# A change to a kernel

A Trainium2 kernel in Tile for eight cores. Each change is traced through the code before it is run; then its result is given, and at the end why.

## The inputs

From the reference program:

~~~python
D_MODEL = 1024
BATCH = 1
SEQ = 1024
DEPTH = 2
GRID_W = 64
NUM_MIXERS = 2
HEAD_DIM = 64
MIX_WIDTH = D_MODEL
A_HEADS = MIX_WIDTH // HEAD_DIM
A_WIN_ROWS = 8
A_WIN_COLS = 16
B_Q_HEADS = MIX_WIDTH // HEAD_DIM
B_KV_HEADS = 4
B_QBLK = 128
ROPE_THETA = 10000.0
ROPE_SECTION = HEAD_DIM // 2
PLE_DIM = 256
NORM_EPS = 1e-6
kernel_name = "hybrid_natten_gqa_axial_rope_encoder"
_drawn_inputs = setup_float32
def setup_float32(seed: int = 0) -> dict:
    key = jax.random.key(0)
    ks = jax.random.split(key, 16)
    n_a = (DEPTH + NUM_MIXERS - 1) // NUM_MIXERS
    n_b = DEPTH // NUM_MIXERS
    kv_w = B_KV_HEADS * HEAD_DIM
    b_in_w = 2 * MIX_WIDTH + 2 * kv_w
    nrm = lambda k, shape, fan: jax.random.normal(k, shape, jnp.float32) * (fan ** -0.5)
    gain = lambda k, shape: 1.0 + 0.05 * jax.random.normal(k, shape, jnp.float32)
    return {
        "x": jax.random.normal(ks[0], (BATCH, SEQ, D_MODEL), jnp.float32),
        "p": jax.random.normal(ks[1], (DEPTH, BATCH, SEQ, PLE_DIM), jnp.float32),
        "norm_g": gain(ks[2], (DEPTH, D_MODEL)),
        "a_w_in": nrm(ks[3], (n_a, D_MODEL, 4 * MIX_WIDTH), D_MODEL),
        "a_rpb": 0.1 * jax.random.normal(ks[4], (n_a, A_HEADS, 2 * A_WIN_ROWS - 1, 2 * A_WIN_COLS - 1), jnp.float32),
        "a_w_out": nrm(ks[5], (n_a, MIX_WIDTH, D_MODEL), MIX_WIDTH),
        "b_w_in": nrm(ks[6], (n_b, D_MODEL, b_in_w), D_MODEL),
        "b_q_norm": gain(ks[7], (n_b, HEAD_DIM)),
        "b_k_norm": gain(ks[8], (n_b, HEAD_DIM)),
        "b_w_out": nrm(ks[9], (n_b, MIX_WIDTH, D_MODEL), MIX_WIDTH),
        "ple_norm_g": gain(ks[10], (DEPTH, D_MODEL)),
        "ple_w_gate": nrm(ks[11], (DEPTH, D_MODEL, D_MODEL), D_MODEL),
        "ple_w_proj": nrm(ks[12], (DEPTH, PLE_DIM, D_MODEL), PLE_DIM),
        "final_norm_g": gain(ks[13], (D_MODEL,)),
    }
def setup_float32(seed=0):
    import zlib
    import numpy as np
    out = dict(_drawn_inputs(seed))
    spreads = {}
    factors = {'norm_g': 7.064, 'a_rpb': 8.0, 'b_q_norm': 8.0, 'b_k_norm': 8.0, 'ple_norm_g': 122.44}
    for name, (base, spread) in spreads.items():
        noise = np.random.default_rng([zlib.crc32(name.encode()), seed]).standard_normal(out[name].shape)
        drawn = base * np.exp(spread * noise) if base else spread * noise
        out[name] = __import__('jax').numpy.asarray(drawn.astype(out[name].dtype))
    for name, factor in factors.items():
        out[name] = (out[name] * factor).astype(out[name].dtype)
    return out
def setup_inputs():
    return {k: jnp.asarray(v).astype(jnp.bfloat16) for k, v in setup_float32(0).items()}
~~~

## The kernel

This version passes the check below.

~~~python
import numpy as np
import ml_dtypes
from concourse import mybir, bass
from concourse.libnrt import logical_to_physical_core_id, get_dma_mask_from_physical, CoreAddress
F32 = mybir.dt.float32
F32R = mybir.dt.float32r
F16 = mybir.dt.float16
BF16 = mybir.dt.bfloat16
ALU = mybir.AluOpType
ACT = mybir.ActivationFunctionType
AX = mybir.AxisListType
EPS = 1e-6
G8 = [list(range(8))]
NEG = 30000.0
def input_shard_spec():
    return {}
def to_rank0(arm):
    me = logical_to_physical_core_id(arm.logical, arm.node_id_4)
    ph = logical_to_physical_core_id(arm.logical - arm.logical % 8, arm.node_id_4)
    ca = CoreAddress.from_physical(ph)
    return ca.pnc, ca.rid, get_dma_mask_from_physical(me, ph)
def host_tables():
    t = np.arange(1024)
    row = (t // 64).astype(np.float32)
    col = (t % 64).astype(np.float32)
    inv = (10000.0 ** (-np.arange(16, dtype=np.float32) * 2.0 / 32)).astype(np.float32)
    ar, ac = row[:, None] * inv, col[:, None] * inv
    c = np.concatenate([np.cos(ar), np.cos(ar), np.cos(ac), np.cos(ac)], 1)
    s = np.concatenate([-np.sin(ar), np.sin(ar), -np.sin(ac), np.sin(ac)], 1)
    rope = np.concatenate([c, s], 1).astype(np.float32)
    qc = np.arange(64)
    cs = np.clip(qc - 8, 0, 48)
    kc = np.arange(64)
    cm = ((kc[None, :] >= cs[:, None]) & (kc[None, :] < cs[:, None] + 16)).astype(np.float32)
    cm = np.concatenate([cm, cm], 0)
    eye = np.eye(128)
    flip = np.kron(np.eye(2), np.eye(64)[::-1])
    consts = np.concatenate([eye, flip, cm, (cm - 1.0) * NEG], 1).astype(ml_dtypes.bfloat16)
    return rope, consts
def kernel(tc, ins, outs):
    nc = tc.nc
    out = outs[0]
    x = ins["x"][0]
    rope_np, consts_np = host_tables()
    rope_d = nc.inline_tensor(rope_np)
    consts_d = nc.inline_tensor(consts_np)
    rpb_pad = nc.dram_tensor("rpb_pad", [1088], BF16)
    pid = nc.partition_id()
    own = bass.ds(pid * 128, 128)
    def pool(name, **kw):
        c = tc.sbuf_pool(name=name, bufs=1, **kw)
        return c, c.__enter__()
    wpc, wp = pool("wts")
    def ppool(name):
        c = tc.psum_pool(name=name, bufs=1)
        return c, c.__enter__()
    def bank(pl, tag, bufs, dt=F32, nb=1):
        return pl.tile([128, nb * 2048 // (4 if dt in (F32, F32R) else 2)], dt, name="pt_" + tag, tag=tag, bufs=bufs)
    def half(n):
        return slice(n * 512, (n + 1) * 512)
    cst = wp.tile([128, 384], BF16, name="cst")
    nc.scalar.dma_start(out=cst[:], in_=consts_d[:, :])
    idb, flip, cm01, cmneg = cst[:, 0:128], cst[:, 128:256], cst[:, 256:320], cst[:, 320:384]
    idh = wp.tile([128, 128], F16, name="idh")
    id32 = wp.tile([128, 128], F32, name="id32")
    mhalf = wp.tile([128, 16], F32, name="mhalf")
    nc.gpsimd.memset(mhalf[:], -0.5)
    aqc, aq = pool("aq", side="right")
    qT = aq.tile([128, 1024], F32R, name="qT")
    kT = aq.tile([128, 1024], F32R, name="kT")
    V = aq.tile([128, 8, 2, 65], F16, name="V")
    nc.gpsimd.memset(V[:, :, :, 64:65], 1.0)
    G = aq.tile([128, 8, 128], F32, name="G")
    Bt = aq.tile([128, 2, 24 * 64], BF16, name="Bt")
    ogT = aq.tile([128, 8, 128], F16, name="ogT")
    rstd = wp.tile([128, 8], F32, name="rstd")
    hrstd = wp.tile([128, 8], F32, name="hrstd")
    ogr = wp.tile([128, 8, 128], F16, name="ogr")
    pac, pa = pool("pa")
    p1c, p1 = ppool("psA")
    x_sb = pa.tile([128, 8, 1024], BF16, name="x_sb")
    wb = pa.tile([128, 8, 4, 128], BF16, name="wb")
    wr = pa.tile([128, 8, 4, 128], F32R, name="wr")
    hT = pa.tile([128, 8, 1024], F32R, name="hT")
    def ld_x(t, e):
        e.dma_start(out=x_sb[:, t, :], in_=x[t * 128:(t + 1) * 128, :])
    def ld_w(s):
        nc.sync.dma_start(out=wb[:, :, s, :], in_=ins["a_w_in"][0].rearrange("(k p) n -> p k n", p=128)[:, :, bass.ds(pid * 128 + s * 1024, 128)])
    gts = wp.tile([128, 4, 8], BF16, name="gts")
    def ld_g(i, g_):
        nc.scalar.dma_start(out=gts[:, i, :], in_=g_.rearrange("(k p) -> p k", p=128), allow_slow_non_contiguous=True)
    ld_x(0, nc.scalar)
    ld_g(0, ins["norm_g"][0])
    ld_x(1, nc.scalar)
    ld_w(0)
    ld_w(1)
    for t in range(2, 8):
        ld_x(t, nc.sync)
    ld_w(2)
    ld_w(3)
    gA = wp.tile([128, 8], F32, name="gA")
    nc.gpsimd.tensor_copy(gA[:], gts[:, 0, :])
    nc.gpsimd.tensor_copy(idh[:], idb)
    nc.gpsimd.tensor_copy(id32[:], idb)
    flat = ins["a_rpb"][0].rearrange("h a b -> h (a b)")
    nc.sync.dma_start(out=rpb_pad[64:64 + 930].rearrange("(h c) -> h c", h=2), in_=flat[bass.ds(pid * 2, 2), :])
    nc.sync.dma_start(out=rpb_pad[0:64], in_=flat[0, 0:64])
    nc.sync.dma_start(out=rpb_pad[994:1088], in_=flat[0, 0:94])
    xo = wp.tile([128, 1024], BF16, name="xo")
    nc.sync.dma_start(out=xo[:], in_=x[own, :])
    Ur = pa.tile([128, 2, 14, 64], BF16, name="Ur")
    for h in range(2):
        for qr in range(2):
            base = 64 + 465 * h + (-6 - qr + 7) * 31 + 15 - 63
            nc.sync.dma_start(out=Ur[qr * 64:qr * 64 + 64, h], in_=bass.AP(rpb_pad, base, [[1, 64], [31, 14], [1, 64]]))
    wout = wp.tile([128, 8, 1024], BF16, name="wout", tag="wo")
    wpj, po, wg = [], [], []
    def load_ple(i):
        wpj.append(wp.tile([128, 2, 1024], BF16, name="wpj%d" % i))
        po.append(wp.tile([128, 256], BF16, name="po%d" % i))
        nc.sync.dma_start(out=wpj[i][:], in_=ins["ple_w_proj"][i].rearrange("(k p) n -> p k n", p=128))
        nc.sync.dma_start(out=po[i][:], in_=ins["p"][i, 0][own, :])
    def load_wg(i, tag):
        wg.append(wp.tile([128, 8, 1024], BF16, name="wg%d" % i, tag=tag))
        nc.sync.dma_start(out=wg[i][:], in_=ins["ple_w_gate"][i].rearrange("(k p) n -> p k n", p=128))
    load_ple(0)
    nc.sync.dma_start(out=wout[:], in_=ins["a_w_out"][0].rearrange("(k p) n -> p k n", p=128))
    for i, g_ in enumerate([ins["ple_norm_g"][0], ins["norm_g"][1], ins["ple_norm_g"][1]]):
        nc.sync.dma_start(out=gts[:, i + 1, :], in_=g_.rearrange("(k p) -> p k", p=128), allow_slow_non_contiguous=True)
    load_wg(0, "wg")
    tab = wp.tile([128, 128], F32, name="tab")
    nc.sync.dma_start(out=tab[:], in_=rope_d[own, :])
    qkg = wp.tile([128, 2, 64], BF16, name="qkg")
    nc.sync.dma_start(out=qkg[:, 0], in_=ins["b_q_norm"][0].partition_broadcast(128))
    nc.sync.dma_start(out=qkg[:, 1], in_=ins["b_k_norm"][0].partition_broadcast(128))
    gfin = wp.tile([128, 1024], BF16, name="gfin")
    nc.sync.dma_start(out=gfin[:], in_=ins["final_norm_g"][:].partition_broadcast(128))
    msc = tc.manual_schedule(engines={mybir.EngineType.PE, mybir.EngineType.Activation, mybir.EngineType.DVE})
    msc.__enter__()
    ss = pa.tile([128, 8], F32, name="ss")
    def x_tile(t):
        for kh in range(2):
            pt = bank(p1, "tp", 2, BF16)
            for j in range(4):
                nc.tensor.transpose(pt[:, j * 128:(j + 1) * 128], x_sb[:, t, (kh * 4 + j) * 128:(kh * 4 + j + 1) * 128], idb)
            dst = hT[:, kh * 4:kh * 4 + 4, t * 128:(t + 1) * 128]
            src = pt[:, 0:512].rearrange("p (a b) -> p a b", b=128)
            if kh == 0:
                nc.vector.tensor_copy(dst, src)
            else:
                nc.scalar.copy(dst, src)
    def ssq_tile(t):
        junk = pa.tile([128, 1024], BF16, name="junk", tag="junk%d" % (t % 2), bufs=1)
        if t % 2 == 0:
            nc.scalar.activation(out=junk[:], in_=x_sb[:, t, :], func=ACT.Square, accum_out=ss[:, t:t + 1])
        else:
            nc.vector.tensor_tensor_reduce(out=junk[:], in0=x_sb[:, t, :], in1=x_sb[:, t, :], scale=1.0, scalar=0.0,
                                           op0=ALU.mult, op1=ALU.add, accum_out=ss[:, t:t + 1])
    def wscale(k, s0, e):
        if e == 0:
            nc.vector.tensor_scalar(wr[:, k, s0:s0 + 2, :], wb[:, k, s0:s0 + 2, :], gA[:, k:k + 1], None, op0=ALU.mult)
        elif e == 1:
            nc.scalar.activation(out=wr[:, k, s0:s0 + 2, :], in_=wb[:, k, s0:s0 + 2, :], func=ACT.Copy, scale=gA[:, k:k + 1])
        else:
            nc.gpsimd.tensor_scalar(wr[:, k, s0:s0 + 2, :], wb[:, k, s0:s0 + 2, :], gA[:, k:k + 1], None, op0=ALU.mult)
    Rbc = pa.tile([128, 1024], F32, name="Rbc")
    pqk = {}
    def proj_qk(s, n):
        pq = bank(p1, "pq", 4)
        for k in range(8):
            nc.tensor.matmul(pq[:], lhsT=wr[:, k, s, :], rhs=hT[:, k, half(n)], start=(k == 0), stop=(k == 7))
        pqk[s, n] = pq
    def rbc(n):
        rb = bank(p1, "sm", 2)
        for t in range(4):
            tt = n * 4 + t
            nc.tensor.matmul(rb[:, t * 128:(t + 1) * 128], lhsT=rstd[:, tt:tt + 1].broadcast_to([128, 128]), rhs=id32[:], start=True, stop=True)
        nc.scalar.copy(Rbc[:, half(n)], rb[:])
    def evac_qk(s, n):
        nc.vector.scalar_tensor_tensor(out=(qT, kT)[s][:, half(n)], in0=pqk[s, n][:], scalar=(0.125, 1.0)[s],
                                       in1=Rbc[:, half(n)], op0=ALU.mult, op1=ALU.mult)
    for t in range(4):
        x_tile(t)
    for k in range(4):
        wscale(k, 0, 0)
        wscale(k + 4, 0, 1)
    for t in range(4, 8):
        x_tile(t)
    for t in range(8):
        ssq_tile(t)
    tmp = wp.tile([128, 8], F32, name="rtmp")
    for k in range(8):
        wscale(k, 2, 2 if k < 4 else (k % 2))
    nc.gpsimd.tensor_scalar(tmp[:], ss[:], 1.0 / 1024, EPS, op0=ALU.mult, op1=ALU.add)
    nc.gpsimd.tensor_tensor(out=rstd[:], in0=tmp[:], in1=mhalf[:, 0:8], op=ALU.pow)
    nc.gpsimd.tensor_scalar(hrstd[:], rstd[:], 0.5, None, op0=ALU.mult)
    for n in range(2):
        for s_ in range(2):
            proj_qk(s_, n)
    rbc(0)
    rbc(1)
    for n in range(2):
        for s_ in range(2):
            evac_qk(s_, n)
    def bias_tile(h):
        ur = Ur[:, h].rearrange("p a b -> p (a b)")
        be = Bt[:, h, 0:896].rearrange("p (a b) -> p a b", b=64)
        for n in range(2):
            up = bank(p1, "tp", 2)
            nc.tensor.matmul(up[:, 0:448], lhsT=flip, rhs=ur[:, n * 448:(n + 1) * 448], start=True, stop=True)
            nc.vector.tensor_tensor(out=be[:, n * 7:n * 7 + 7], in0=up[:, 0:448].rearrange("p (a b) -> p a b", b=64),
                                    in1=cm01.unsqueeze(1).broadcast_to([128, 7, 64]), op=ALU.mult)
        nc.gpsimd.tensor_tensor(out=be, in0=be, in1=cmneg.unsqueeze(1).broadcast_to([128, 14, 64]), op=ALU.add)
        nc.gpsimd.tensor_copy(Bt[:, h, 896:1536], Bt[:, h, 128:768])
        nc.gpsimd.memset(Bt[0:64, h, 896 + 512:1536], -NEG)
        nc.gpsimd.memset(Bt[64:128, h, 896:896 + 64], -NEG)
        nc.gpsimd.memset(Bt[64:128, h, 1536 - 64:1536], -NEG)
    def vg(t):
        pv = bank(p1, "sm", 2)
        for k in range(8):
            nc.tensor.matmul(pv[:, 0:256], lhsT=hT[:, k, t * 128:(t + 1) * 128], rhs=wr[:, k, 2:4, :].rearrange("p a b -> p (a b)"), start=(k == 0), stop=(k == 7))
        nc.vector.tensor_scalar(V[:, t, :, 0:64], pv[:, 0:128].rearrange("p (h d) -> p h d", d=64), rstd[:, t:t + 1], None, op0=ALU.mult)
        th = aq.tile([128, 128], F32, name="th", tag="th", bufs=8)
        gs = aq.tile([128, 128], F32, name="gs", tag="gs", bufs=8)
        nc.scalar.activation(out=th[:], in_=pv[:, 128:256], func=ACT.Tanh, scale=hrstd[:, t:t + 1])
        nc.scalar.activation(out=gs[:], in_=pv[:, 128:256], func=ACT.Copy, scale=hrstd[:, t:t + 1])
        nc.gpsimd.tensor_tensor(out=th[:], in0=th[:], in1=gs[:], op=ALU.mult)
        nc.gpsimd.tensor_tensor(out=G[:, t, :], in0=th[:], in1=gs[:], op=ALU.add)
    vg(0)
    vg(1)
    bias_tile(0)
    vg(2)
    vg(3)
    bias_tile(1)
    for t in range(4, 8):
        vg(t)
    def ple_pre(i, al):
        tp = al(BF16)
        pT = wp.tile([128, 2, 128], BF16, name="pT%d" % i)
        for k in range(2):
            nc.tensor.transpose(tp[:, k * 128:(k + 1) * 128], po[i][:, k * 128:(k + 1) * 128], idb)
        nc.scalar.copy(pT[:].rearrange("p a b -> p (a b)"), tp[:, 0:256])
        hp = wp.tile([128, 1024], F32, name="hp%d" % i, tag="hp")
        for n in range(2):
            pp = al(F32)
            for k in range(2):
                nc.tensor.matmul(pp[:], lhsT=pT[:, k, :], rhs=wpj[i][:, k, half(n)], start=(k == 0), stop=(k == 1))
            nc.scalar.mul(hp[:, half(n)], pp[:], 0.5)
        return hp
    hp0 = ple_pre(0, lambda dt: bank(p1, "pq", 4, dt))
    p1c.__exit__(None, None, None)
    pac.__exit__(None, None, None)
    bwc, bw = pool("bw")
    win = bw.tile([128, 8, 2560], BF16, name="win")
    kTa = bw.tile([128, 8, 4, 128], F16, name="kTa")
    Va = bw.tile([128, 8, 4, 65], F16, name="Va")
    Vl = bw.tile([128, 4, 65], F16, name="Vl")
    Mz = bw.tile([128, 16, 65], BF16, name="Mz")
    qTa = bw.tile([128, 16, 128], F16, name="qTa")
    wsrc = ins["b_w_in"][0].rearrange("(k p) n -> p k n", p=128)
    load_ple(1)
    for c0, c1 in ((1024, 1536), (0, 1024), (1536, 2560)):
        nc.sync.dma_start(out=win[:, :, c0:c1], in_=wsrc[:, :, c0:c1])
    wbo = wp.tile([128, 8, 1024], BF16, name="wbo")
    nc.sync.dma_start(out=wbo[:], in_=ins["b_w_out"][0].rearrange("(k p) n -> p k n", p=128))
    load_wg(1, "wo")
    CG, SG = [], []
    for i, sc in ((0, 0.125), (1, 1.0)):
        cg = wp.tile([128, 64], F32, name="cg%d" % i)
        sg = wp.tile([128, 2, 2, 16], F32, name="sg%d" % i)
        nc.gpsimd.tensor_tensor(out=cg[:], in0=tab[:, 0:64], in1=qkg[:, i], op=ALU.mult)
        gv = qkg[:, i].rearrange("p (s u f) -> p s u f", s=2, u=2)
        tv = tab[:, 64:128].rearrange("p (s u f) -> p s u f", s=2, u=2)
        for u in range(2):
            nc.gpsimd.tensor_tensor(out=sg[:, :, u], in0=tv[:, :, u], in1=gv[:, :, 1 - u], op=ALU.mult)
        if sc != 1.0:
            nc.gpsimd.tensor_scalar(cg[:], cg[:], sc, None, op0=ALU.mult)
            nc.gpsimd.tensor_scalar(sg[:], sg[:], sc, None, op0=ALU.mult)
        CG.append(cg)
        SG.append(sg)
    nc.gpsimd.memset(kTa[64:128], 0.0)
    nc.gpsimd.memset(kTa[64:65], 1.0)
    nc.gpsimd.memset(qTa[64:128], 0.0)
    nc.gpsimd.memset(Vl[:, :, 64:65], 1.0)
    nc.gpsimd.memset(Mz[:], 0.0)
    aac, aa = pool("aa", side="right")
    p2c_, pA = ppool("psB")
    def geom(b):
        if b < 2:
            return 0, 512
        if b >= 6:
            return 512, 512
        return (2 * b - 4) * 64, 640
    U = {}
    def a_S(b):
        ks, nk = geom(b)
        S = [bank(pA, "S", 3, nb=2), bank(pA, "S", 3, nb=2)]
        for o, n in ((0, 512), (512, nk - 512)):
            if n:
                for h in range(2):
                    nc.tensor.matmul(S[h][:, o:o + n], lhsT=qT[64 * h:64 * h + 64, b * 128:(b + 1) * 128],
                                     rhs=kT[64 * h:64 * h + 64, ks + o:ks + o + n], start=True, stop=True)
        U[b] = dict(S=S, rs=aa.tile([128, 2], F32, name="rs", tag="rs", bufs=3),
                    mx=aa.tile([128, 2], F32, name="mx", tag="mx", bufs=3), PT={}, P={})
    def a_soft(b, h):
        ks, nk = geom(b)
        u = U[b]
        if nk == 512:
            off = (ks // 64 - 2 * b + 6) * 64
            bias = Bt[:, h, off:off + 512]
        else:
            bias = Bt[:, h, 896:1536]
        Sn = aa.tile([128, 640], F32, name="Sn", tag="Sn", bufs=3)
        nc.vector.tensor_tensor_reduce(out=Sn[:, 0:nk], in0=u["S"][h][:, 0:nk], in1=bias, scale=-1.0, scalar=3.0e38,
                                       op0=ALU.add, op1=ALU.min, accum_out=u["mx"][:, h:h + 1])
        P = aa.tile([128, 640], F16, name="P", tag="P", bufs=3)
        nc.scalar.activation(out=P[:, 0:nk], in_=Sn[:, 0:nk], func=ACT.Exp, scale=-1.0, bias=u["mx"][:, h:h + 1])
        u["P"][h] = P
    def a_T(b, h):
        ks, nk = geom(b)
        u = U[b]
        ptp = bank(pA, "ptp", 1, F16)
        for c in range(nk // 128):
            nc.tensor.transpose(ptp[:, c * 128:(c + 1) * 128], u["P"][h][:, c * 128:(c + 1) * 128], idh[:])
        PT = aa.tile([128, 640], F16, name="PT", tag="PT", bufs=3)
        if h == 0:
            nc.vector.tensor_copy(PT[:, 0:nk], ptp[:, 0:nk])
        else:
            nc.scalar.copy(PT[:, 0:nk], ptp[:, 0:nk])
        u["PT"][h] = PT
    pob = bank(pA, "po", 1)
    potb = pob[:].bitcast(F16)
    def a_AV(b, h):
        ks, nk = geom(b)
        u = U[b]
        nch = nk // 128
        base = (b % 2) * 132
        for c in range(nch):
            nc.tensor.matmul(pob[:, base + h * 65:base + (h + 1) * 65], lhsT=u["PT"][h][:, c * 128:(c + 1) * 128], rhs=V[:, ks // 128 + c, h, :],
                             start=(c == 0), stop=(c == nch - 1))
    def a_og(b):
        u = U[b]
        base = (b % 2) * 132
        pv = pob[:, base:base + 130].rearrange("p (h d) -> p h d", d=65)
        nc.vector.reciprocal(u["rs"][:].unsqueeze(2), pv[:, :, 64:65])
        rG = aa.tile([128, 2, 64], F32, name="rG", tag="rG", bufs=3)
        nc.gpsimd.tensor_tensor(out=rG[:], in0=G[:, b, :].rearrange("p (h d) -> p h d", d=64), in1=u["rs"][:].unsqueeze(2).broadcast_to([128, 2, 64]), op=ALU.mult)
        og = aa.tile([128, 128], F16, name="og", tag="og", bufs=3)
        nc.vector.tensor_tensor(out=og[:].rearrange("p (h d) -> p h d", d=64), in0=pv[:, :, 0:64], in1=rG[:], op=ALU.mult)
        u["og"] = og
    def a_ogT(b):
        og = U[b]["og"]
        tb = 544 + (b % 2) * 128
        nc.tensor.transpose(potb[:, tb:tb + 128], og[:], idh[:])
        nc.scalar.copy(ogT[:, b, :], potb[:, tb:tb + 128])
    a_S(0)
    for i in range(18):
        if i < 16:
            a_soft(i // 2, i % 2)
        if 0 <= i - 1 < 16:
            a_T((i - 1) // 2, (i - 1) % 2)
        if i % 2 == 0 and i // 2 + 1 < 8:
            a_S(i // 2 + 1)
        if 0 <= i - 2 < 16:
            a_AV((i - 2) // 2, (i - 2) % 2)
        if i >= 4 and i % 2 == 0:
            a_og((i - 4) // 2)
        if i >= 5 and i % 2 == 1:
            a_ogT((i - 5) // 2)
    a_og(7)
    a_ogT(7)
    with tc.collective(replica_groups=G8, shared_outs=[ogr[:]], sems=1) as cc:
        n = cc.remote_dma_broadcast_einops(ogr[:], ogT[:], remote_sem=cc.sems[0], rearrange="R p S f -> S p R f")
        cc.wait_inc(cc.sems[0], n, acquire=[ogr[:]])
    p2c_.__exit__(None, None, None)
    aac.__exit__(None, None, None)
    aqc.__exit__(None, None, None)
    p2c, p2 = pool("p2", side="right")
    p3c, p3 = ppool("psC")
    def pS():
        return bank(p3, "S", 2, nb=2)
    def pst(dt=F32):
        return bank(p3, "st", 3, dt)
    xh0 = p2.tile([128, 1024], F32, name="xh0", tag="xh")
    nc.gpsimd.tensor_tensor(out=xh0[:], in0=xo[:], in1=hp0[:], op=ALU.add)
    def gain_T(src, gi, dst, k0, nk):
        tp = pst(F16)
        for j in range(nk):
            nc.tensor.transpose(tp[:, j * 128:(j + 1) * 128], src[:, (k0 + j) * 128:(k0 + j + 1) * 128], idh[:])
        nc.vector.tensor_tensor(out=dst[:, k0:k0 + nk, :], in0=tp[:, 0:nk * 128].rearrange("p (a b) -> p a b", b=128),
                                in1=gts[:, gi, k0:k0 + nk].unsqueeze(2).broadcast_to([128, nk, 128]), op=ALU.mult)
    def acc(py, lT, w, c0, ks):
        for k in ks:
            nc.tensor.matmul(py, lhsT=lT[:, k, :], rhs=w[:, k, c0:c0 + 512], start=(k == 0), stop=(k == 7))
    def sq_acc(src, s2, j, sl):
        jk = p2.tile([128, 512], BF16, name="jk", tag="jk", bufs=1)
        nc.scalar.activation(out=jk[:, 0:sl.stop - sl.start], in_=src[:, sl], func=ACT.Square, accum_out=s2[:, j:j + 1])
    def mean_eps(s2, nm, n):
        s1 = p2.tile([128, 4], F32, name=nm + "s1")
        a_ = s1[:, 0:1]
        nc.gpsimd.tensor_tensor(out=a_, in0=s2[:, 0:1], in1=s2[:, 1:2], op=ALU.add)
        for j in range(2, n):
            nc.gpsimd.tensor_tensor(out=a_, in0=a_, in1=s2[:, j:j + 1], op=ALU.add)
        nc.gpsimd.tensor_scalar(a_, a_, 1.0 / 1024, EPS, op0=ALU.mult, op1=ALU.add)
        return a_
    def rsq(src, nm, mulby=None):
        r = p2.tile([128, 1], F32, name=nm + "r")
        nc.gpsimd.tensor_tensor(out=r[:], in0=src, in1=mhalf[:, 0:1], op=ALU.pow)
        if mulby is not None:
            nc.gpsimd.tensor_scalar(r[:], r[:], mulby, None, op0=ALU.mult)
        return r
    PIECES = ((0, 512), (512, 256), (768, 256))
    def out_and_ple(i, lT, w, xres, hp, xh, nm, fin):
        x1h = p2.tile([128, 1024], F16, name="x1h", tag="xh16", bufs=2)
        xp = p2.tile([128, 1024], F32, name="xp", tag="xp")
        hTp = p2.tile([128, 8, 128], F16, name="hTp", tag="hT16", bufs=2)
        s2 = p2.tile([128, 2], F32, name=nm + "s2")
        py, pg = pS(), pS()
        gi = 1 + 2 * i
        acc(py[:, half(0)], lT, w, 0, range(8))
        nc.vector.tensor_tensor(out=x1h[:, half(0)], in0=py[:, half(0)], in1=xres[:, half(0)], op=ALU.add)
        sq_acc(x1h, s2, 0, half(0))
        acc(py[:, half(1)], lT, w, 512, range(4))
        gain_T(x1h, gi, hTp, 0, 4)
        acc(py[:, half(1)], lT, w, 512, range(4, 8))
        nc.vector.tensor_tensor(out=x1h[:, half(1)], in0=py[:, half(1)], in1=xres[:, half(1)], op=ALU.add)
        sq_acc(x1h, s2, 1, half(1))
        acc(pg[:, half(0)], hTp, wg[i], 0, range(4))
        gain_T(x1h, gi, hTp, 4, 4)
        acc(pg[:, half(1)], hTp, wg[i], 512, range(4))
        nc.vector.tensor_tensor(out=xp[:], in0=py[:], in1=xh[:], op=ALU.add)
        hr = rsq(mean_eps(s2, nm, 2), nm, 0.5)
        for n in range(2):
            acc(pg[:, half(n)], hTp, wg[i], n * 512, range(4, 8))
        for j, (c0, cw) in enumerate(PIECES):
            sl = slice(c0, c0 + cw)
            t_ = p2.tile([128, 512], F32, name="t_ple", tag="t_ple", bufs=3)
            nc.scalar.activation(out=t_[:, 0:cw], in_=pg[:, sl], func=ACT.Tanh, scale=hr[:])
            nc.vector.tensor_tensor(out=t_[:, 0:cw], in0=t_[:, 0:cw], in1=hp[:, sl], op=ALU.mult)
            fin(j, sl, t_[:, 0:cw], xp)
    x2h = p2.tile([128, 1024], F16, name="x2h", tag="xh16", bufs=2)
    x2 = p2.tile([128, 1024], F32, name="x2")
    hT2 = p2.tile([128, 8, 128], F16, name="hT2", tag="hT16", bufs=2)
    s2b = p2.tile([128, 4], F32, name="s2b")
    pkv = bank(p3, "o", 1)
    pq = [None]
    def fin0(j, sl, u, xp):
        nc.vector.tensor_tensor(out=x2h[:, sl], in0=u, in1=xp[:, sl], op=ALU.add)
        nc.gpsimd.tensor_tensor(out=x2[:, sl], in0=u, in1=xp[:, sl], op=ALU.add)
        sq_acc(x2h, s2b, j, sl)
        k0, nk = sl.start // 128, (sl.stop - sl.start) // 128
        gain_T(x2h, 2, hT2, k0, nk)
        acc(pkv[:], hT2, win, 1024, range(k0, k0 + nk))
        if j == 0:
            pq[0] = pS()
            acc(pq[0][:, half(0)], hT2, win, 0, range(4))
    out_and_ple(0, ogr, wout, xo, hp0, xh0, "pl0", fin0)
    pq = pq[0]
    acc(pq[:, half(0)], hT2, win, 0, range(4, 8))
    me2 = mean_eps(s2b, "b", 3)
    epsr = p2.tile([128, 1], F32, name="epsr")
    nc.gpsimd.tensor_scalar(epsr[:], me2, EPS, None, op0=ALU.mult)
    r2 = rsq(me2, "b")
    hr2 = p2.tile([128, 1], F32, name="hr2")
    nc.gpsimd.tensor_scalar(hr2[:], r2[:], 0.5, None, op0=ALU.mult)
    v3 = lambda a: a.rearrange("p (h d) -> p h d", d=64)
    def nr_stats(src, nh):
        w = nh * 64
        sq = p2.tile([128, 512], F32, name="sq", tag="sq", bufs=2)
        nc.scalar.activation(out=sq[:, 0:w], in_=src, func=ACT.Square)
        ssq = p2.tile([128, 8], F32, name="ssq", tag="ssq", bufs=2)
        nc.vector.reduce_sum(out=ssq[:, 0:nh], in_=v3(sq[:, 0:w]), axis=AX.X)
        rr = p2.tile([128, 8], F32, name="rr", tag="rr", bufs=3)
        tmp = p2.tile([128, 8], F32, name="rrt", tag="rrt", bufs=2)
        nc.gpsimd.tensor_scalar(tmp[:, 0:nh], ssq[:, 0:nh], 1.0 / 64, epsr[:], op0=ALU.mult, op1=ALU.add)
        nc.gpsimd.tensor_tensor(out=rr[:, 0:nh], in0=tmp[:, 0:nh], in1=mhalf[:, 0:nh], op=ALU.pow)
        return rr
    def rope(src, xs, eng, nh, i):
        w = nh * 64
        t1 = p2.tile([128, 512], F32, name="t1", tag="t1", bufs=2)
        t2 = p2.tile([128, 512], F32, name="t2", tag="t2", bufs=2)
        nc.vector.tensor_tensor(out=v3(t1[:, 0:w]), in0=v3(src), in1=CG[i][:].unsqueeze(1).broadcast_to([128, nh, 64]), op=ALU.mult)
        xv = xs.rearrange("p (h s u f) -> p h s u f", s=2, u=2, f=16)
        tv = t2[:, 0:w].rearrange("p (h s u f) -> p h s u f", s=2, u=2, f=16)
        for u in range(2):
            eng.tensor_tensor(out=tv[:, :, :, u], in0=xv[:, :, :, 1 - u], in1=SG[i][:, :, u].unsqueeze(1).broadcast_to([128, nh, 2, 16]), op=ALU.mult)
        nc.vector.tensor_tensor(out=t1[:, 0:w], in0=t1[:, 0:w], in1=t2[:, 0:w], op=ALU.add)
        return t1
    ql = p2.tile([128, 1024], F16, name="ql")
    GB = p2.tile([128, 1024], F32, name="GB")
    kTl = p2.tile([64, 4, 128], F16, name="kTl")
    kl = p2.tile([128, 256], F16, name="kl")
    def q_T(n):
        tq = pst(F16)
        for h in range(8):
            hh = n * 8 + h
            nc.tensor.transpose(tq[0:64, h * 128:(h + 1) * 128], ql[:, hh * 64:(hh + 1) * 64], idh[:])
        nc.vector.tensor_copy(qTa[0:64, n * 8:(n + 1) * 8].rearrange("p a b -> p (a b)"), tq[0:64, :])
    def scale_heads(dst, t1, rr, nh):
        nc.vector.tensor_tensor(out=v3(dst), in0=v3(t1), in1=rr[:, 0:nh].unsqueeze(2).broadcast_to([128, nh, 64]), op=ALU.mult)
    rrk = nr_stats(pkv[:, 0:256], 4)
    tk1 = rope(pkv[:, 0:256], pkv[:, 0:256], nc.vector, 4, 1)
    nc.scalar.activation(out=Vl[:, :, 0:64], in_=v3(pkv[:, 256:512]), func=ACT.Copy, scale=r2[:])
    rr0 = nr_stats(pq[:, half(0)], 8)
    scale_heads(kl[:], tk1[:, 0:256], rrk, 4)
    acc(pq[:, half(1)], hT2, win, 512, range(6))
    tk = pst(F16)
    for h in range(4):
        nc.tensor.transpose(tk[0:64, h * 128:(h + 1) * 128], kl[:, h * 64:(h + 1) * 64], idh[:])
    acc(pq[:, half(1)], hT2, win, 512, range(6, 8))
    nc.vector.tensor_copy(kTl[:].rearrange("p a b -> p (a b)"), tk[0:64, 0:512])
    with tc.collective(replica_groups=G8, shared_outs=[kTa[0:64], Va[:]], sems=2) as cc:
        n1 = cc.remote_dma_broadcast_einops(Va[:], Vl[:], remote_sem=cc.sems[0], repeat="R p h f -> S p R h f")
        n2 = cc.remote_dma_broadcast_einops(kTa[0:64], kTl[:], remote_sem=cc.sems[1], repeat="R p h f -> S p R h f")
        cc.wait_inc(cc.sems[0], n1, acquire=[Va[:]])
        cc.wait_inc(cc.sems[1], n2, acquire=[kTa[0:64]])
    t10 = rope(pq[:, half(0)], pq[:, half(0)], nc.vector, 8, 0)
    scale_heads(ql[:, half(0)], t10[:], rr0, 8)
    pg = pS()
    acc(pg[:, half(0)], hT2, win, 1536, range(8))
    q_T(0)
    acc(pg[:, half(1)], hT2, win, 2048, range(8))
    xs = p2.tile([128, 512], F32, name="xs")
    nc.scalar.copy(xs[:], pq[:, half(1)])
    rr1 = nr_stats(pq[:, half(1)], 8)
    t11 = rope(pq[:, half(1)], xs[:], nc.gpsimd, 8, 0)
    t_ = p2.tile([128, 1024], F32, name="tg", tag="xp")
    gs_ = p2.tile([128, 1024], F32, name="gs_", tag="xh")
    nc.scalar.activation(out=t_[:], in_=pg[:], func=ACT.Tanh, scale=hr2[:])
    nc.scalar.activation(out=gs_[:], in_=pg[:], func=ACT.Copy, scale=hr2[:])
    nc.gpsimd.tensor_tensor(out=t_[:], in0=t_[:], in1=gs_[:], op=ALU.mult)
    nc.gpsimd.tensor_tensor(out=GB[:], in0=t_[:], in1=gs_[:], op=ALU.add)
    for h in range(8):
        nc.scalar.activation(out=ql[:, 512 + h * 64:512 + (h + 1) * 64], in_=t11[:, h * 64:(h + 1) * 64], func=ACT.Copy, scale=rr1[:, h:h + 1])
    ogb = p2.tile([128, 1024], F16, name="ogb", tag="xh16", bufs=2)
    def p1_head(h):
        kv = h // 4
        S = pS()
        for n in range(2):
            nc.tensor.matmul(S[:, half(n)], lhsT=qTa[:, h, :], rhs=kTa[:, 4 * n:4 * n + 4, kv, :], start=True, stop=True)
        nc.vector.reduce_max(out=Mz[:, h, 64:65], in_=S[:], axis=AX.X, negate=True)
    def p1_row(kv):
        mr = pst()
        for j in range(4):
            nc.tensor.matmul(mr[0:65, j * 128:(j + 1) * 128], lhsT=Mz[:, 4 * kv + j, :], rhs=idb, start=True, stop=True)
        nc.scalar.copy(qTa[64:65, 4 * kv:4 * kv + 4, :].rearrange("p a b -> p (a b)"), mr[64:65, :])
    def st_exp(kv, c):
        st = pst()
        nc.tensor.matmul(st[:], lhsT=kTa[:, c, kv, :], rhs=qTa[:, 4 * kv:4 * kv + 4, :].rearrange("p a b -> p (a b)"), start=True, stop=True)
        pt = p2.tile([128, 512], F16, name="ptB", tag="ptB", bufs=4)
        nc.scalar.activation(out=pt[:], in_=st[:], func=ACT.Exp)
        return pt
    def av(kv, c, pt, o):
        for j in range(4):
            nc.tensor.matmul(o[:, j * 65:(j + 1) * 65], lhsT=pt[:, j * 128:(j + 1) * 128], rhs=Va[:, c, kv, :], start=(c == 0 and j == 0), stop=(c == 7), skip_group_check=True)
    def fin(kv, o):
        ov = o[:, 0:260].rearrange("p (h d) -> p h d", d=65)
        rc = p2.tile([128, 4], F32, name="rc", tag="rc", bufs=2)
        nc.vector.reciprocal(rc[:].unsqueeze(2), ov[:, :, 64:65])
        on = p2.tile([128, 256], F32, name="on", tag="on", bufs=2)
        nc.vector.tensor_tensor(out=v3(on[:]), in0=ov[:, :, 0:64], in1=rc[:].unsqueeze(2).broadcast_to([128, 4, 64]), op=ALU.mult)
        sl = slice(kv * 256, (kv + 1) * 256)
        e = nc.vector if kv == 3 else nc.gpsimd
        e.tensor_tensor(out=ogb[:, sl], in0=on[:], in1=GB[:, sl], op=ALU.mult)
    ogTb = p2.tile([128, 8, 128], F16, name="ogTb", tag="hT16", bufs=2)
    def ogb_T(kv):
        tp = pst(F16)
        for j in range(2):
            nc.tensor.transpose(tp[:, j * 128:(j + 1) * 128], ogb[:, (kv * 2 + j) * 128:(kv * 2 + j + 1) * 128], idh[:])
        nc.vector.tensor_copy(ogTb[:, kv * 2:kv * 2 + 2, :].rearrange("p a b -> p (a b)"), tp[:, 0:256])
    for h in range(4):
        p1_head(h)
    p1_row(0)
    nexth = 4
    hp1 = xh1 = None
    for kv in range(4):
        o = bank(p3, "o", 1)
        prev = None
        for c in range(8):
            pt = st_exp(kv, c)
            if (c % 2 == 0 or kv == 0) and nexth < 16:
                if nexth == 6:
                    q_T(1)
                if kv > 0 or c in (0, 1, 3, 5, 7):
                    p1_head(nexth)
                    nexth += 1
            if prev is not None:
                av(kv, c - 1, prev, o)
            prev = pt
            if c == 6 and kv < 3:
                p1_row(kv + 1)
            if c == 3 and kv > 0:
                ogb_T(kv - 1)
        av(kv, 7, prev, o)
        fin(kv, o)
        if kv == 2:
            hp1 = ple_pre(1, lambda dt: pst(dt))
            xh1 = p2.tile([128, 1024], F32, name="xh1", tag="xh")
            nc.gpsimd.tensor_tensor(out=xh1[:], in0=x2[:], in1=hp1[:], op=ALU.add)
    ogb_T(3)
    x4 = p2.tile([128, 1024], F32, name="x4", tag="x4")
    x4g = p2.tile([128, 1024], F32, name="x4g", tag="xs4g")
    s2f = p2.tile([128, 4], F32, name="s2f")
    def fin1(j, sl, u, xp):
        nc.vector.tensor_tensor(out=x4[:, sl], in0=u, in1=xp[:, sl], op=ALU.add)
        sq_acc(x4, s2f, j, sl)
        if j < 2:
            nc.gpsimd.tensor_tensor(out=x4g[:, sl], in0=x4[:, sl], in1=gfin[:, sl], op=ALU.mult)
        else:
            nc.vector.tensor_tensor(out=x4g[:, sl], in0=x4[:, sl], in1=gfin[:, sl], op=ALU.mult)
    out_and_ple(1, ogTb, wbo, x2, hp1, xh1, "pl1", fin1)
    rf = rsq(mean_eps(s2f, "fin", 3), "fin")
    yo = wp.tile([128, 2, 512], BF16, name="yo")
    nc.scalar.activation(out=yo[:, 0], in_=x4g[:, half(0)], func=ACT.Copy, scale=rf[:])
    nc.vector.tensor_scalar(yo[:, 1], x4g[:, half(1)], rf[:], None, op0=ALU.mult)
    msc.__exit__(None, None, None)
    p3c.__exit__(None, None, None)
    p2c.__exit__(None, None, None)
    bwc.__exit__(None, None, None)
    fpc, fp = pool("fin")
    yall = fp.tile([128, 2, 8, 512], BF16, name="yall")
    od = out[0].rearrange("(r p) f -> p r f", p=128)
    with tc.collective(replica_groups=G8, shared_outs=[yall[:]], sems=2) as cc:
        for arm in tc.SwitchCoreId([mybir.EngineType.Pool], n=128):
            pnc, rid, mask = to_rank0(arm)
            for n in range(2):
                cc.remote_dma_fused([bass.RemoteDMATransfer(dma_engine_mask=mask, srcs=[yo[:, n]],
                    dsts=[bass.Dst(yall[:, n, arm.logical % 8], rid=rid, pnc=pnc, write_sem=cc.sems[n].sem)])])
            if arm.logical % 8 == 0:
                for n in range(2):
                    cc.wait_inc(cc.sems[n], 4 * 16 + 4 * 8, acquire=[yall[:, n]])
    for n in range(2):
        with tc.If(pid == 0):
            nc.sync.dma_start(out=od[:, :, half(n)], in_=yall[:, n])
    fpc.__exit__(None, None, None)
    wpc.__exit__(None, None, None)
~~~

## The check

Each version is built for the chip and then run in the instruction-level simulator with its race detector on. The run must end, and the outputs must be finite and agree with the reference within bounds. A version can fail by a data race, a semaphore race, a deadlock, NaN or inf, wrong values, a read of memory that it has not written, or a refusal by the build. The simulator fills memory that was never written with NaN and refuses most reads of bytes that still belong to an earlier tile. Tile gives a tile its slot at its first write; tiles of one tag take their slots in the order in which the code first writes them, while other ready work may be reordered; a deadlock over slots is found when the kernel is built.

## Change 1, to the kernel above

~~~diff
--- before.py
+++ after.py
@@ -62,9 +62,19 @@
     nc.scalar.dma_start(out=cst[:], in_=consts_d[:, :])
     idb, flip, cm01, cmneg = cst[:, 0:128], cst[:, 128:256], cst[:, 256:320], cst[:, 320:384]
     idh = wp.tile([128, 128], F16, name="idh")
-    id32 = wp.tile([128, 128], F32, name="id32")
     mhalf = wp.tile([128, 16], F32, name="mhalf")
     nc.gpsimd.memset(mhalf[:], -0.5)
+    kTa = wp.tile([128, 8, 4, 128], F16, name="kTa")
+    qTa = wp.tile([128, 16, 128], F16, name="qTa")
+    Mz = wp.tile([128, 16, 66], BF16, name="Mz")
+    Vl = wp.tile([128, 4, 65], F16, name="Vl")
+    one2 = float(np.array([1.0, 1.0], np.float16).view(np.float32)[0])
+    f32v = lambda a: a.bitcast(F32)
+    nc.gpsimd.memset(f32v(kTa[64:128].rearrange("p a b c -> p (a b c)")), 0.0)
+    nc.gpsimd.memset(f32v(kTa[64:65].rearrange("p a b c -> p (a b c)")), one2)
+    nc.gpsimd.memset(f32v(qTa[64:128].rearrange("p a b -> p (a b)")), 0.0)
+    nc.gpsimd.memset(f32v(Mz[:].rearrange("p a b -> p (a b)")), 0.0)
+    nc.gpsimd.memset(Vl[:, :, 64:65], 1.0)
     aqc, aq = pool("aq", side="right")
     qT = aq.tile([128, 1024], F32R, name="qT")
     kT = aq.tile([128, 1024], F32R, name="kT")
@@ -89,19 +99,19 @@
     gts = wp.tile([128, 4, 8], BF16, name="gts")
     def ld_g(i, g_):
         nc.scalar.dma_start(out=gts[:, i, :], in_=g_.rearrange("(k p) -> p k", p=128), allow_slow_non_contiguous=True)
-    ld_x(0, nc.scalar)
+    for t in range(3):
+        ld_x(t, nc.scalar)
     ld_g(0, ins["norm_g"][0])
-    ld_x(1, nc.scalar)
+    ld_x(3, nc.scalar)
     ld_w(0)
     ld_w(1)
-    for t in range(2, 8):
+    for t in range(4, 8):
         ld_x(t, nc.sync)
     ld_w(2)
     ld_w(3)
     gA = wp.tile([128, 8], F32, name="gA")
     nc.gpsimd.tensor_copy(gA[:], gts[:, 0, :])
     nc.gpsimd.tensor_copy(idh[:], idb)
-    nc.gpsimd.tensor_copy(id32[:], idb)
     flat = ins["a_rpb"][0].rearrange("h a b -> h (a b)")
     nc.sync.dma_start(out=rpb_pad[64:64 + 930].rearrange("(h c) -> h c", h=2), in_=flat[bass.ds(pid * 2, 2), :])
     nc.sync.dma_start(out=rpb_pad[0:64], in_=flat[0, 0:64])
@@ -170,38 +180,18 @@
         for k in range(8):
             nc.tensor.matmul(pq[:], lhsT=wr[:, k, s, :], rhs=hT[:, k, half(n)], start=(k == 0), stop=(k == 7))
         pqk[s, n] = pq
+    idr = wp.tile([128, 128], F32R, name="idr")
+    nc.gpsimd.tensor_copy(idr[:], idb)
+    rhl = wp.tile([128, 2, 8], F32R, name="rhl")
     def rbc(n):
         rb = bank(p1, "sm", 2)
         for t in range(4):
-            tt = n * 4 + t
-            nc.tensor.matmul(rb[:, t * 128:(t + 1) * 128], lhsT=rstd[:, tt:tt + 1].broadcast_to([128, 128]), rhs=id32[:], start=True, stop=True)
+            for u in range(2):
+                nc.tensor.matmul(rb[:, t * 128:(t + 1) * 128], lhsT=rhl[:, u, n * 4 + t:n * 4 + t + 1].broadcast_to([128, 128]), rhs=idr[:], start=(u == 0), stop=(u == 1))
         nc.scalar.copy(Rbc[:, half(n)], rb[:])
     def evac_qk(s, n):
         nc.vector.scalar_tensor_tensor(out=(qT, kT)[s][:, half(n)], in0=pqk[s, n][:], scalar=(0.125, 1.0)[s],
                                        in1=Rbc[:, half(n)], op0=ALU.mult, op1=ALU.mult)
-    for t in range(4):
-        x_tile(t)
-    for k in range(4):
-        wscale(k, 0, 0)
-        wscale(k + 4, 0, 1)
-    for t in range(4, 8):
-        x_tile(t)
-    for t in range(8):
-        ssq_tile(t)
-    tmp = wp.tile([128, 8], F32, name="rtmp")
-    for k in range(8):
-        wscale(k, 2, 2 if k < 4 else (k % 2))
-    nc.gpsimd.tensor_scalar(tmp[:], ss[:], 1.0 / 1024, EPS, op0=ALU.mult, op1=ALU.add)
-    nc.gpsimd.tensor_tensor(out=rstd[:], in0=tmp[:], in1=mhalf[:, 0:8], op=ALU.pow)
-    nc.gpsimd.tensor_scalar(hrstd[:], rstd[:], 0.5, None, op0=ALU.mult)
-    for n in range(2):
-        for s_ in range(2):
-            proj_qk(s_, n)
-    rbc(0)
-    rbc(1)
-    for n in range(2):
-        for s_ in range(2):
-            evac_qk(s_, n)
     def bias_tile(h):
         ur = Ur[:, h].rearrange("p a b -> p (a b)")
         be = Bt[:, h, 0:896].rearrange("p (a b) -> p a b", b=64)
@@ -226,14 +216,6 @@
         nc.scalar.activation(out=gs[:], in_=pv[:, 128:256], func=ACT.Copy, scale=hrstd[:, t:t + 1])
         nc.gpsimd.tensor_tensor(out=th[:], in0=th[:], in1=gs[:], op=ALU.mult)
         nc.gpsimd.tensor_tensor(out=G[:, t, :], in0=th[:], in1=gs[:], op=ALU.add)
-    vg(0)
-    vg(1)
-    bias_tile(0)
-    vg(2)
-    vg(3)
-    bias_tile(1)
-    for t in range(4, 8):
-        vg(t)
     def ple_pre(i, al):
         tp = al(BF16)
         pT = wp.tile([128, 2, 128], BF16, name="pT%d" % i)
@@ -247,16 +229,44 @@
                 nc.tensor.matmul(pp[:], lhsT=pT[:, k, :], rhs=wpj[i][:, k, half(n)], start=(k == 0), stop=(k == 1))
             nc.scalar.mul(hp[:, half(n)], pp[:], 0.5)
         return hp
-    hp0 = ple_pre(0, lambda dt: bank(p1, "pq", 4, dt))
+    for t in range(4):
+        x_tile(t)
+    for k in range(4):
+        wscale(k, 0, 0)
+        wscale(k + 4, 0, 1)
+    proj_qk(0, 0)
+    x_tile(4)
+    x_tile(5)
+    proj_qk(1, 0)
+    x_tile(6)
+    x_tile(7)
+    for t in range(8):
+        ssq_tile(t)
+    tmp = wp.tile([128, 8], F32, name="rtmp")
+    for k in range(8):
+        wscale(k, 2, 2 if k < 4 else (k % 2))
+    nc.gpsimd.tensor_scalar(tmp[:], ss[:], 1.0 / 1024, EPS, op0=ALU.mult, op1=ALU.add)
+    nc.gpsimd.tensor_tensor(out=rstd[:], in0=tmp[:], in1=mhalf[:, 0:8], op=ALU.pow)
+    nc.gpsimd.tensor_scalar(hrstd[:], rstd[:], 0.5, None, op0=ALU.mult)
+    proj_qk(0, 1)
+    proj_qk(1, 1)
+    bias_tile(0)
+    bias_tile(1)
+    hp0 = ple_pre(0, lambda dt: bank(p1, "sm", 2, dt))
+    nc.vector.tensor_copy(rhl[:, 0], rstd[:])
+    nc.vector.tensor_tensor(out=rhl[:, 1], in0=rstd[:], in1=rhl[:, 0], op=ALU.subtract)
+    rbc(0)
+    rbc(1)
+    for n in range(2):
+        for s_ in range(2):
+            evac_qk(s_, n)
+    for t in range(8):
+        vg(t)
     p1c.__exit__(None, None, None)
     pac.__exit__(None, None, None)
     bwc, bw = pool("bw")
     win = bw.tile([128, 8, 2560], BF16, name="win")
-    kTa = bw.tile([128, 8, 4, 128], F16, name="kTa")
     Va = bw.tile([128, 8, 4, 65], F16, name="Va")
-    Vl = bw.tile([128, 4, 65], F16, name="Vl")
-    Mz = bw.tile([128, 16, 65], BF16, name="Mz")
-    qTa = bw.tile([128, 16, 128], F16, name="qTa")
     wsrc = ins["b_w_in"][0].rearrange("(k p) n -> p k n", p=128)
     load_ple(1)
     for c0, c1 in ((1024, 1536), (0, 1024), (1536, 2560)):
@@ -264,25 +274,6 @@
     wbo = wp.tile([128, 8, 1024], BF16, name="wbo")
     nc.sync.dma_start(out=wbo[:], in_=ins["b_w_out"][0].rearrange("(k p) n -> p k n", p=128))
     load_wg(1, "wo")
-    CG, SG = [], []
-    for i, sc in ((0, 0.125), (1, 1.0)):
-        cg = wp.tile([128, 64], F32, name="cg%d" % i)
-        sg = wp.tile([128, 2, 2, 16], F32, name="sg%d" % i)
-        nc.gpsimd.tensor_tensor(out=cg[:], in0=tab[:, 0:64], in1=qkg[:, i], op=ALU.mult)
-        gv = qkg[:, i].rearrange("p (s u f) -> p s u f", s=2, u=2)
-        tv = tab[:, 64:128].rearrange("p (s u f) -> p s u f", s=2, u=2)
-        for u in range(2):
-            nc.gpsimd.tensor_tensor(out=sg[:, :, u], in0=tv[:, :, u], in1=gv[:, :, 1 - u], op=ALU.mult)
-        if sc != 1.0:
-            nc.gpsimd.tensor_scalar(cg[:], cg[:], sc, None, op0=ALU.mult)
-            nc.gpsimd.tensor_scalar(sg[:], sg[:], sc, None, op0=ALU.mult)
-        CG.append(cg)
-        SG.append(sg)
-    nc.gpsimd.memset(kTa[64:128], 0.0)
-    nc.gpsimd.memset(kTa[64:65], 1.0)
-    nc.gpsimd.memset(qTa[64:128], 0.0)
-    nc.gpsimd.memset(Vl[:, :, 64:65], 1.0)
-    nc.gpsimd.memset(Mz[:], 0.0)
     aac, aa = pool("aa", side="right")
     p2c_, pA = ppool("psB")
     def geom(b):
@@ -292,14 +283,17 @@
             return 512, 512
         return (2 * b - 4) * 64, 640
     U = {}
+    Sring = pA.tile([128, 2048], F32, name="Sring")
     def a_S(b):
         ks, nk = geom(b)
-        S = [bank(pA, "S", 3, nb=2), bank(pA, "S", 3, nb=2)]
-        for o, n in ((0, 512), (512, nk - 512)):
-            if n:
-                for h in range(2):
-                    nc.tensor.matmul(S[h][:, o:o + n], lhsT=qT[64 * h:64 * h + 64, b * 128:(b + 1) * 128],
-                                     rhs=kT[64 * h:64 * h + 64, ks + o:ks + o + n], start=True, stop=True)
+        S = []
+        for h in range(2):
+            base = ((2 * b + h) % 3) * 640
+            cut = {0: 512, 640: 384, 1280: 256}[base]
+            S.append(Sring[:, base:base + 640])
+            for o, n in ((0, cut), (cut, nk - cut)):
+                nc.tensor.matmul(S[h][:, o:o + n], lhsT=qT[64 * h:64 * h + 64, b * 128:(b + 1) * 128],
+                                 rhs=kT[64 * h:64 * h + 64, ks + o:ks + o + n], start=True, stop=True) if n else None
         U[b] = dict(S=S, rs=aa.tile([128, 2], F32, name="rs", tag="rs", bufs=3),
                     mx=aa.tile([128, 2], F32, name="mx", tag="mx", bufs=3), PT={}, P={})
     def a_soft(b, h):
@@ -319,7 +313,7 @@
     def a_T(b, h):
         ks, nk = geom(b)
         u = U[b]
-        ptp = bank(pA, "ptp", 1, F16)
+        ptp = bank(pA, "ptp", 3, F16)
         for c in range(nk // 128):
             nc.tensor.transpose(ptp[:, c * 128:(c + 1) * 128], u["P"][h][:, c * 128:(c + 1) * 128], idh[:])
         PT = aa.tile([128, 640], F16, name="PT", tag="PT", bufs=3)
@@ -381,6 +375,20 @@
         return bank(p3, "S", 2, nb=2)
     def pst(dt=F32):
         return bank(p3, "st", 3, dt)
+    CG, SG = [], []
+    for i, sc in ((0, 0.125), (1, 1.0)):
+        cg = wp.tile([128, 64], F32, name="cg%d" % i)
+        sg = wp.tile([128, 2, 2, 16], F32, name="sg%d" % i)
+        nc.gpsimd.tensor_tensor(out=cg[:], in0=tab[:, 0:64], in1=qkg[:, i], op=ALU.mult)
+        gv = qkg[:, i].rearrange("p (s u f) -> p s u f", s=2, u=2)
+        tv = tab[:, 64:128].rearrange("p (s u f) -> p s u f", s=2, u=2)
+        for u in range(2):
+            nc.gpsimd.tensor_tensor(out=sg[:, :, u], in0=tv[:, :, u], in1=gv[:, :, 1 - u], op=ALU.mult)
+        if sc != 1.0:
+            nc.gpsimd.tensor_scalar(cg[:], cg[:], sc, None, op0=ALU.mult)
+            nc.gpsimd.tensor_scalar(sg[:], sg[:], sc, None, op0=ALU.mult)
+        CG.append(cg)
+        SG.append(sg)
     xh0 = p2.tile([128, 1024], F32, name="xh0", tag="xh")
     nc.gpsimd.tensor_tensor(out=xh0[:], in0=xo[:], in1=hp0[:], op=ALU.add)
     def gain_T(src, gi, dst, k0, nk):
@@ -542,7 +550,7 @@
     def p1_row(kv):
         mr = pst()
         for j in range(4):
-            nc.tensor.matmul(mr[0:65, j * 128:(j + 1) * 128], lhsT=Mz[:, 4 * kv + j, :], rhs=idb, start=True, stop=True)
+            nc.tensor.matmul(mr[0:65, j * 128:(j + 1) * 128], lhsT=Mz[:, 4 * kv + j, 0:65], rhs=idb, start=True, stop=True)
         nc.scalar.copy(qTa[64:65, 4 * kv:4 * kv + 4, :].rearrange("p a b -> p (a b)"), mr[64:65, :])
     def st_exp(kv, c):
         st = pst()
~~~

### Trace

1. The hunks, in order.
 - `id32` goes. `kTa`, `qTa`, `Mz` (row 65 to 66) and `Vl` move from pool `bw` to `wp`, and their memsets become F32 views on GpSimd.
 - The `x` loads are redistributed: tiles 0 to 3 go on the scalar queue, 4 to 7 on sync.
 - `rbc` uses F32R `idr` and a two-part `rhl`, two matmuls per 128 columns, tag `sm`.
 - The phase-A calls are reordered, and `ple_pre(0)` takes tag `sm` instead of `pq`.
 - The `CG`/`SG` block moves after the `psC` pool opens.
 - The scores move to one tile `Sring` [128, 2048] F32; `ptp` goes from 1 to 3 slots.
 - `p1_row` slices `Mz[:, 4 * kv + j, 0:65]`.

2. F32 memsets. `kTa[64:128]` flattens to 4096 F16, or 2048 F32. `qTa` gives 2048 F16, or 1024 F32. `Mz` gives 16*66 = 1056 BF16, or 528 F32. All are whole words. `one2` is the bit pattern 0x3C003C00, a finite float32 that survives the trip through a Python float, so each half-word of partition 64 reads back as 1.0. Could the ones land under the zeros? Both memsets write the same tile on GpSimd in that code order and overlap, so Tile's write-after-write tracking orders them; partition 64 is also served by one Q7 core for both.

3. Who writes the moved tiles before they are read? `kTa[0:64]` comes from the collective and `kTa[64:128]` from the memsets. `qTa[0:64]` comes from `q_T`, row 64 from `p1_row`, and the rest from the memset. `Vl[:, :, 0:64]` comes from the scalar activation, column 64 from the memset. `Mz` is zeroed whole, then `p1_head` fills column 64. The matmul reads 0:65, giving 65 output rows for `mr[0:65]`. The extra column 65 is never used. No bytes are missing.

4. Space, in bytes per partition. `wp`: 1088 (`cst`, `idh`, `mhalf`) + 14920 (four moved tiles) + 64 + 2048 `ogr` + 96 + 2048 `xo` + 16384 `wo` + 9216 (both `wpj`/`po`) + 16384 `wg` + 512 + 256 + 2048 + 608 (`idr`, `rhl`, `rtmp`) + 1024 `pT` + 4096 `hp` + 16384 `wbo` + 1024 `cg`/`sg` + 2048 `yo` = 90248. `aq`: 4096*2 + 2080 + 4096 + 6144 + 2048 + 8192 = 30752. `pa`: 16384 + 8192 + 16384 + 32768 + 3584 + 32 + 4096 + 4096 = 85536. The sum is 206536. The Trainium skill's SBUF page gives about 208 KiB usable, so about 6300 bytes remain, and 32-byte padding of small tiles costs a few hundred at most. In the later phase `bw` lost what `wp` gained. It fits.

5. DMA reorder. Every `x_sb[:, t, :]` is still written once: t = 0, 1, 2, 3 on scalar and 4 to 7 on sync. `gts[:, 0]` still precedes `gA`. Closed by the ranges.

6. `rbc`. `idr` is a GpSimd copy into F32R, just as `wscale` with e = 2 writes `wr`. `rhl[:, 0]` is the F32R copy of `rstd`, and `rhl[:, 1]` the remainder. Both are written on DVE before the `rbc` calls. Is the accumulation sound in a shared bank? For t = 0, u = 0 clears the bank's bits and writes columns 0:128; u = 1 adds. For t = 1, u = 0 clears the bits again, but columns 0:128 are finished and keep their data. At t = 3 the columns are 384:512. The Trainium skill's PSUM page says `first_mm` clears bits, not data, so no open group is hurt. The output at (m, n) is hi + lo of `rstd` at token n, which is the old value to within rounding. The operands are both F32R; the stationary is a step-0 view as before. The skill does not say whether F32R restricts such a step.

7. Phase-A order and slots. `psA` holds tp 2 + pq 4 + sm 2 = 8 banks. `proj_qk(0, 0)` reads `hT` columns 0:512 (x tiles 0 to 3) and `wr` s = 0 for all k, scaled on DVE (0 to 3) and ACT (4 to 7) beforehand. `proj_qk(0, 1)` follows x tiles 4 to 7. Four `pq` tiles are live until `evac_qk`; is a fifth asked for first? `ple_pre` now takes `sm`, so no. Its three `sm` tiles: the third waits for the ACT copy into `pT`, which precedes both `mul`s on ACT and depends only on the transposes. `rbc(0)` then takes the slot of the first `pp`, freed by its `mul`; `rbc(1)` the next; `vg(0)` waits for the `Rbc` copy. Each release is earlier in every manual queue than what it frees. On DVE, `rhl` waits for GpSimd `rstd`, which needs `ss` from `ssq_tile`, already earlier on ACT and DVE. `bias_tile`'s GpSimd work follows DVE writes that need nothing from `rstd`. No cycle forms.

8. `Sring` geometry. It is 8192 bytes, 4 banks; with `ptp` 3 and `po` 1 the total is 8. Slot 0 covers 0:640, cut at 512. Slot 1 covers 640:1280, cut 384, ending at 1024. Slot 2 covers 1280:1920, cut 256, ending at 1536. So no matmul crosses a bank. For nk = 512 the second pieces are 0, 128 and 256 columns; the zero is skipped. For nk = 640 they are 128, 256 and 384.

9. Is an unread score overwritten? `a_S(b)` runs at i = 2(b-1) and writes units 2b and 2b+1 over units 2b-3 and 2b-2. At i = 0, `a_S(1)` writes unit 2 into slot 2 (fresh) and unit 3 into slot 0, whose unit 0 was read by `a_soft(0, 0)` just above. At i = 6, `a_S(4)` puts units 8 and 9 in slots 2 and 0, over units 5 and 6, read at i = 5 and i = 6. At i = 12, `a_S(7)` puts units 14 and 15 in slots 2 and 0, over 11 and 12, both read. All closed by the order in the loop.

10. Do neighbouring slots collide? At i = 0, PE writes unit 2 in bank 2 (1280:1536) while unit 1, at 1024:1280 of that bank, awaits the DVE read at i = 1. Data is kept and each score group is one start/stop matmul, so cleared bits change nothing. The simultaneous access remains: `Sring` is one tile, and Tile serialises any two engines on one bank within a tensor. Those edges follow code order, which both manual queues also follow, so they cannot close a loop.

11. `ptp` with three slots only loosens waits. `CG`/`SG` are built before `rope` is called, from `tab` and `qkg` in the still-open `wp`.

12. Weighing. No access was found without a writer, an order or room. The riskiest new access is the PE write into an `Sring` bank beside a score DVE still reads, closed by the same-bank ordering within one tile and by `a_soft` preceding `a_S` in the loop. The F32R broadcast stationary and the roughly 6 KiB SBUF margin leave a smaller doubt at the build. The forecast is a pass.

Verdict before the run: it passes the check (chance of passing: 83 in 100).

### Result

The version failed with a data race.

~~~text
concourse.bass_interp.WorkerRaceCondition: Worker process crashed during simulation: 1 (exit code 1), 2 (exit code 1), 3 (exit code 1), 4 (exit code 1), 5 (exit code 1), 6 (exit code 1), 7 (exit code 1), 8 (exit code 1)
Worker 1 raised bass_rust.PsumBankConflict: PSUM bank conflict (core 0): PE WRITE(Sring_577) and the earlier PE WRITE(Sring_577) both use PSUM bank 2, partitions 0-31, and nothing orders them: the earlier instruction is PE instruction #284 and engine PE is only synchronized with PE instructions through #274. PSUM collision: two Tensor Engine matmuls from different row tiles (stationary operands at SBUF partitions 0 and 64, tiling mode 64x128) write the same PSUM bank quadrant (partitions 0-127 and 0-127) without ordering. The PE array runs different row tiles of one tiling mode concurrently; o [cut]
Prior Instruction I-616 :  PE Matmult out=[dt.float32@Sring_577_set+1024:[[2048, 128], [1, 256]]] in=[dt.float32r@kT_124_set+384:[[1024, 64], [1, 256]], dt.float32r@qT_123_set+256:[[1024, 64], [1, 128]]] start_tensor_calc=True stop_tensor_calc=True tile_size=(64, 128) tile_position=(0, 0)  layer=timed_kernel
Current Instruction I-617 :  PE Matmult out=[dt.float32@Sring_577_set+1280:[[2048, 128], [1, 256]]] in=[dt.float32r@kT_124_set+65536:[[1024, 64], [1, 256]], dt.float32r@qT_123_set+65792:[[1024, 64], [1, 128]]] start_tensor_calc=True stop_tensor_calc=True tile_size=(64, 128) tile_position=(64, 0)  layer=timed_kernel
Prior Instruction Traceback:
File "kernel.py", line 357, in kernel
a_S(i // 2 + 1)
File "kernel.py", line 295, in a_S
nc.tensor.matmul(S[h][:, o:o + n], lhsT=qT[64 * h:64 * h + 64, b * 128:(b + 1) * 128],
~~~

## Trying a fix

Both writes belong to `a_S(2)`. I-616 is head 0, unit 4, slot 1: base 640 plus `cut` 384 gives `+1024`, 256 columns, row tile 0. I-617 is head 1, unit 5, slot 2, from base 1280, row tile 64. Bank 2 holds columns 1024 to 1535, so both write it back to back. The message says PE is synchronized with PE only through #274, and I-616 is #284. Tile adds nothing beyond queue order here, and row tiles run concurrently. The 640-column ring of `Sring` caused it: slots 0/1 and 1/2 share banks while heads alternate. A repair must keep row tiles in separate banks: head 0 in banks 0-1, head 1 in 2-3. Reuse must then follow each head's own `a_soft`, so `a_S` goes per head.

~~~diff
--- before.py
+++ after.py
@@ -285,16 +285,15 @@
     U = {}
     Sring = pA.tile([128, 2048], F32, name="Sring")
-    def a_S(b):
+    def a_S(b, h):
         ks, nk = geom(b)
-        S = []
-        for h in range(2):
-            base = ((2 * b + h) % 3) * 640
-            cut = {0: 512, 640: 384, 1280: 256}[base]
-            S.append(Sring[:, base:base + 640])
-            for o, n in ((0, cut), (cut, nk - cut)):
-                nc.tensor.matmul(S[h][:, o:o + n], lhsT=qT[64 * h:64 * h + 64, b * 128:(b + 1) * 128],
-                                 rhs=kT[64 * h:64 * h + 64, ks + o:ks + o + n], start=True, stop=True) if n else None
-        U[b] = dict(S=S, rs=aa.tile([128, 2], F32, name="rs", tag="rs", bufs=3),
-                    mx=aa.tile([128, 2], F32, name="mx", tag="mx", bufs=3), PT={}, P={})
+        if h == 0:
+            U[b] = dict(S={}, rs=aa.tile([128, 2], F32, name="rs", tag="rs", bufs=3),
+                        mx=aa.tile([128, 2], F32, name="mx", tag="mx", bufs=3), PT={}, P={})
+        S = Sring[:, h * 1024:h * 1024 + 640]
+        for o, n in ((0, 512), (512, nk - 512)):
+            if n:
+                nc.tensor.matmul(S[:, o:o + n], lhsT=qT[64 * h:64 * h + 64, b * 128:(b + 1) * 128],
+                                 rhs=kT[64 * h:64 * h + 64, ks + o:ks + o + n], start=True, stop=True)
+        U[b]["S"][h] = S
     def a_soft(b, h):
         ks, nk = geom(b)
@@ -348,5 +347,6 @@
         nc.tensor.transpose(potb[:, tb:tb + 128], og[:], idh[:])
         nc.scalar.copy(ogT[:, b, :], potb[:, tb:tb + 128])
-    a_S(0)
+    a_S(0, 0)
+    a_S(0, 1)
     for i in range(18):
         if i < 16:
@@ -354,6 +354,6 @@
         if 0 <= i - 1 < 16:
             a_T((i - 1) // 2, (i - 1) % 2)
-        if i % 2 == 0 and i // 2 + 1 < 8:
-            a_S(i // 2 + 1)
+        if i < 14:
+            a_S(i // 2 + 1, i % 2)
         if 0 <= i - 2 < 16:
             a_AV((i - 2) // 2, (i - 2) % 2)
~~~

Each bank of `Sring` now receives one row tile only. Iterations 0 to 13 issue units 2 to 15, each after the `a_soft` of the unit it replaces and two iterations before its own read. Two pieces fit in two banks, and the eight-bank total is unchanged. Every new wait points to earlier code, so no cycle is expected. A second fault hidden later, around the F32 memset views or SBUF space, is the main remaining risk. Chance of passing: 86 in 100.

The patched version passed the check.

The run confirms that one row tile per `Sring` bank removes the conflict, and that the new `a_S` order builds without a deadlock; the patched version was not run on a chip. It cures the fault. Separate banks were not the only possible repair, as the text before the run has it: an order beyond the PE queue between the two writes would also do. The patch gives up the three-slot ring: head 1's next scores are now issued one iteration later, after `a_soft` of its current block. The four banks and three `ptp` slots stay. The code shows no other matmul with a 64-row stationary operand to mend.

## Why change 1 failed

The Trainium skill's PSUM page gives the rule: TensorE writes from different row tiles may not reach one bank × quadrant at the same time, even at disjoint columns. Before the change, each score tile from `bank(pA, "S", 3, nb=2)` owned two whole banks, and a slot passed to another head only after DVE had read it. A chip would be harmed: that page measured error 1004 at four or more fp32 columns per matmul.

The trace in hindsight. Step 10 went wrong. It found the shared bank but asked only about PE against DVE, then relied on "Tile serialises any two engines on one bank within a tensor". The second party was PE itself, and two TensorE instructions get queue order only.

Step 8 computed the cuts 384 and 256, which show that neighbouring slots share a bank, but never asked which partitions `lhsT` starts at. The printed `qT[64 * h:64 * h + 64, ...]` with h = 0 and 1 would have shown two row tiles.

Step 9's order of reads and reuse holds. Two details of the trace are off without bearing on the result. Step 1 says all the moved memsets became F32 views, but the one on `Vl` did not. Step 10 puts unit 1 at 1024:1280 of the bank, but with nk = 512 it ends at 1152. Step 12 named the reader hazard as the riskiest, which was the wrong neighbour. The patched version passed with the F32R broadcast stationary and the SBUF layout unchanged, so the doubts of step 12 about them did not come true.

To carry over. When PSUM outputs are packed so that two of them share a bank, check the start partition and height of each matmul's stationary operand: matmuls in different row tiles of one tiling mode that write the same partition quadrants need separate banks, or an order beyond the PE queue.
